# A change to a kernel

A Trainium2 kernel in Tile for eight cores. Each change is traced through the code before it is run; then its result is given, and at the end why.

## The inputs

From the reference program:

~~~python
D_MODEL = 1024
BATCH = 1
SEQ = 1024
DEPTH = 2
CTX_LEN = 256
GRID_W = 64
D_MIX = D_MODEL
NORM_EPS = 1e-6
A_WIDTH = D_MIX // 4
A_GROUPS = 4
A_CHUNK = 128
A_LN_EPS = 1e-5
B_HEADS = 4
B_HEAD_DIM = D_MIX // 16
B_WIDTH = B_HEADS * 2 * B_HEAD_DIM
B_QBLOCK = 128
ROPE_THETA = 10000.0
C_HEADS = 4
C_HEAD_DIM = D_MIX // 16
C_WIDTH = C_HEADS * C_HEAD_DIM
C_CONV = 5
C_CHUNK = 64
IN_SPLITS = [A_WIDTH] * 3 + [B_WIDTH] * 4 + [C_WIDTH] * 4 + [C_HEADS] * 4
D_IN = sum(IN_SPLITS)
IN_OFFSETS = [int(o) for o in np.cumsum(IN_SPLITS)[:-1]]
kernel_name = 'hybrid_gmlp_diffattn_gdn_prefix_block'
_drawn_inputs = setup_float32
def setup_float32(seed: int = 0) -> dict:
    key = jax.random.key(0)
    ks = jax.random.split(key, 20)
    f32 = jnp.float32
    nrm = lambda k, s: jax.random.normal(k, s, dtype=f32)
    dt = jnp.exp(jax.random.uniform(ks[17], (DEPTH, 2, C_HEADS), dtype=f32,
                                    minval=math.log(1e-3), maxval=math.log(1e-1)))
    return {
        'x': nrm(ks[0], (BATCH, SEQ, D_MODEL)),
        'c': nrm(ks[1], (BATCH, D_MODEL)),
        'ctx': nrm(ks[2], (BATCH, CTX_LEN, D_MODEL)),
        'c_ctx': nrm(ks[3], (D_MODEL,)),
        'w_ada': nrm(ks[4], (DEPTH, D_MODEL, 3 * D_MODEL)) * (0.5 * D_MODEL ** -0.5),
        'b_ada': nrm(ks[5], (DEPTH, 3 * D_MODEL)) * 0.02,
        'norm_w': 1.0 + 0.02 * nrm(ks[6], (DEPTH, D_MODEL)),
        'w_in': nrm(ks[7], (DEPTH, D_MODEL, D_IN)) * D_MODEL ** -0.5,
        'w_out': nrm(ks[8], (DEPTH, D_MIX, D_MODEL)) * D_MIX ** -0.5,
        'a_ln_w': 1.0 + 0.02 * nrm(ks[9], (DEPTH, A_WIDTH)),
        'a_ws': nrm(ks[10], (DEPTH, A_GROUPS, A_CHUNK, A_CHUNK)) * A_CHUNK ** -0.5,
        'a_bs': 1.0 + 0.02 * nrm(ks[11], (DEPTH, A_GROUPS, A_CHUNK)),
        'b_lam': nrm(ks[12], (DEPTH, 4, B_HEAD_DIM)) * 0.1,
        'b_subln_w': 1.0 + 0.02 * nrm(ks[13], (DEPTH, 2 * B_HEAD_DIM)),
        'c_conv_w': nrm(ks[14], (DEPTH, C_CONV, 3 * C_WIDTH)) * C_CONV ** -0.5,
        'c_a_log': jnp.log(jax.random.uniform(ks[15], (DEPTH, 2, C_HEADS), dtype=f32, minval=1.0, maxval=16.0)),
        'c_dt_bias': dt + jnp.log(-jnp.expm1(-dt)),
        'c_norm_w': 1.0 + 0.02 * nrm(ks[16], (DEPTH, C_HEAD_DIM)),
        'final_norm_w': 1.0 + 0.02 * nrm(ks[18], (D_MODEL,)),
    }
def setup_float32(seed=0):
    import zlib
    import numpy as np
    out = dict(_drawn_inputs(seed))
    spreads = {}
    factors = {'ctx': 2.696,
     'norm_w': 6.181,
     'a_ln_w': 8.0,
     'a_bs': 8.0,
     'b_lam': 8.0,
     'b_subln_w': 64.0,
     'c_a_log': 3.483,
     'c_norm_w': 64.0,
     'final_norm_w': 8.364,
     'c_dt_bias': 2.696}
    for name, (base, spread) in spreads.items():
        noise = np.random.default_rng([zlib.crc32(name.encode()), seed]).standard_normal(out[name].shape)
        drawn = base * np.exp(spread * noise) if base else spread * noise
        out[name] = __import__('jax').numpy.asarray(drawn.astype(out[name].dtype))
    for name, factor in factors.items():
        out[name] = (out[name] * factor).astype(out[name].dtype)
    return out
def setup_inputs():
    return {k: jnp.asarray(v).astype(jnp.bfloat16) for k, v in setup_float32(0).items()}
~~~

## The kernel

This version passes the check below. Parts that the changes do not touch are left out, as marked.

~~~python
import math
import numpy as np
import concourse.bass as bass
from concourse import mybir
dt = mybir.dt
A = mybir.AluOpType
F = mybir.ActivationFunctionType
X = mybir.AxisListType.X
F32, F16, BF = dt.float32, dt.float16, dt.bfloat16
AXES = ("core_a", "core_b", "hbm")
G8 = [list(range(8))]
YS = 64.0
NT = 10
GRP = [(0, 4), (4, 8), (8, 10)]
FB, FC, FY = 482, 320, 192
W32, W16 = 394, 1042
# ... lines 17 to 22 left out
def _tables():
# ... lines 24 to 39 left out
    n_ = np.arange(128)
    same = (n_[:, None] // 16) == (n_[None, :] // 16)
    for r in range(8):
# ... lines 43 to 54 left out
        f16[r, :, 384:512] = -(same & (ob_ < oa)).astype(np.float32)
        f16[r, :, 512:640] = -(~same & (ob_ < oa)).astype(np.float32)
        f16[r, :, 640:768] = same
        f16[r, :, 768:784] = (n_[:, None] % 16) == np.arange(16)[None, :]
        f16[r, :, 784 + p0] = -1.0 / 16
        f16[r, 64 + d * 4 + h, 912] = 1.0
        f16[r, 72 + d * 4 + h, 913] = 1.0
    return f32, f16
# ... lines 63 to 68 stand in the diff
    def mm(o, l, r, start=True, stop=True, **k):
        return PE.matmul(o, lhsT=l, rhs=r, start=start, stop=stop, **k)
    def tt(e, o, a, b, op):
        return e.tensor_tensor(out=o, in0=a, in1=b, op=op)
    def ts(e, o, a, s1, s2, op0, op1):
        return e.tensor_scalar(out=o, in0=a, scalar1=s1, scalar2=s2, op0=op0, op1=op1)
    def stt(e, o, a, s, b, op0, op1):
        return e.scalar_tensor_tensor(out=o, in0=a, scalar=s, in1=b, op0=op0, op1=op1)
    def bc(ap, ax, shape):
        return ap.unsqueeze(ax).to_broadcast(shape)
    with tc.sbuf_pool(name="cst", bufs=1) as cst, tc.sbuf_pool(name="wk", bufs=1) as wk, \
            tc.sbuf_pool(name="wk2", bufs=2) as wk2, \
            tc.psum_pool(name="pc", bufs=3) as pcp, tc.psum_pool(name="pd", bufs=1) as pdp, tc.psum_pool(name="pb", bufs=2) as pbp:
        def cp(shape=(128, 512), dtype=F32):
            return pcp.tile(list(shape), dtype, name="cps", tag="c")
        def dp(shape=(128, 512), dtype=F32):
            return pdp.tile(list(shape), dtype, name="dps", tag="d")
        def bp():
            return pbp.tile([128, 1024], F32, name="bps", tag="b")
        spid = S.partition_id()
# ... lines 89 to 106 stand in the diff
        def gate_on(t_, src):
            V.tensor_copy(t_, src)
        def load_stg(l, gate=None):
            wi = ins["w_in"][l].rearrange("(k p) c -> p k c", p=128)
            t_ = wk.tile([128, 8, 784], BF, name="stg", tag="stg")
            if gate is not None and l == 1:
                gate_on(t_[0:1, 0, 0:1], gate)
                gate_on(t_[0:1, 0, 768:769], gate)
            SY.dma_start(out=t_[:, 0:4, 0:768], in_=wi[:, 0:4, 2816:3584])
            SY.dma_start(out=t_[:, :, 768:784], in_=wi[:, :, 3840:3856])
            return t_
        def load_stg2(l, t_, gate):
            wi = ins["w_in"][l].rearrange("(k p) c -> p k c", p=128)
            gate_on(t_[0:1, 4, 0:1], gate)
            SY.dma_start(out=t_[:, 4:8, 0:768], in_=wi[:, 4:8, 2816:3584])
        def load_wb(l, gate=None):
            wi = ins["w_in"][l].rearrange("(k p) c -> p k c", p=128)
            t_ = wk.tile([128, 8, 1536], BF, name="WB", tag="WB")
            for a, b in ((0, 512), (512, 1024), (1024, 1536)):
                if gate is not None:
                    gate_on(t_[0:1, 0, a:a + 1], gate)
                SY.dma_start(out=t_[:, :, a:b], in_=wi[:, :, 768 + a:768 + b])
            return t_
        def load_wz(l, gate=None):
            wi = ins["w_in"][l].rearrange("(k p) c -> p k c", p=128)
            t_ = wk.tile([128, 8, 1536], BF, name="WZ", tag="WZ")
# ... lines 133 to 137 left out
        def load_wo(l, gate=None):
            t_ = wk.tile([128, 8, 1024], BF, name="Wo", tag="Wo")
# ... lines 140 to 143 left out
        stg = load_stg(0)
        S.dma_start(out=xs[1][:], in_=ins["ctx"][0, bass.ds(spid * 32, 32), :])
        t32 = cst.tile([128, W32], F32, name="t32")
        S.dma_start(out=t32[:], in_=tab32[bass.ds(spid, 1)][0])
        cs = t32[:, 0:256].rearrange("p (a b) -> p a b", b=128)
        id32, pcs = t32[:, 256:384], t32[:, 384:394]
        crow = cst.tile([20, 128], BF, name="crow")
# ... lines 151 to 153 left out
        for z in range(3):
            r0, c0 = (10, 0) if z == 2 else (0, 64 * z)
            SY.dma_start(out=crow[r0:r0 + 10, c0:c0 + 64], in_=cwi[:, bass.ds(hp * 64 + 256 * z, 64)])
        aldt = cst.tile([128, 2, 2, 8], BF, name="aldt")
        SY.dma_start(out=aldt[:, 0], in_=ins["c_a_log"][:, :, :].rearrange("l d h -> l (d h)").partition_broadcast(128))
        SY.dma_start(out=aldt[:, 1], in_=ins["c_dt_bias"][:, :, :].rearrange("l d h -> l (d h)").partition_broadcast(128))
        wsr = wk.tile([128, 2, 4, 128], BF, name="wsr", tag="GT")
        SY.dma_start(out=wsr[:], in_=ins["a_ws"][:, :, :, :].rearrange("l g i j -> i l g j"))
        wsrc = wk.tile([32, 4, 128], BF, name="wsrc", tag="AT")
        SY.dma_start(out=wsrc[:], in_=ins["a_ws"][0, :, bass.ds((pid % 4) * 32, 32), :].rearrange("g i j -> i g j"))
        bsb = wk.tile([128, 2, 2, 128], BF, name="bsb", tag="UW")
        bsc = wk.tile([128, 2, 32], BF, name="bsc", tag="Sa")
        for g in range(2):
            q = g * 64
            for l in range(2):
                SY.dma_start(out=bsb[q:q + 64, l], in_=ins["a_bs"][l, g:4:2, :].partition_broadcast(64))
# ... lines 170 to 179 stand in the diff
        V.memset(onesb[:], 1.0)
        ones16 = cst.tile([128, 128], F16, name="ones16")
        V.memset(ones16[:], 1.0)
        def rsqrt_(o, i, n, w):
            tt(P, o, i, mhalf[0:n, 0:w], A.pow)
        I32 = dt.int32
# ... lines 186 to 208 stand in the diff
            for j in range(3):
                for k in range(8):
                    mm(ps[:, 2 * j:2 * j + 2], wt[:, k, j * 128:(j + 1) * 128], cact[:, :, k], k == 0, k == 7)
            snd = cst.tile([128, 3, 2], F32, name="adas%d" % l)
            tt(V, snd[:], ps[:, 0:6].rearrange("p (a b) -> p a b", b=2), bc(vec[:, 32 + 3 * l:35 + 3 * l], 2, [128, 3, 2]), A.add)
            with tc.collective(replica_groups=G8, shared_outs=[ada[l][:]], sems=1) as cc:
                (s,) = cc.sems
                n = cc.remote_dma_broadcast_einops(ada[l][:].rearrange("p (r j) v -> p r (j v)", j=3), snd[:].rearrange("p j v -> p (j v)"), remote_sem=s, repeat="R p f -> S p R f")
                cc.wait_inc(s, n, acquire=[ada[l][:]])
            sc = cst.tile([128, 2, 8], F32, name="sc%d" % l)
            sh = cst.tile([128, 2, 8], F32, name="sh%d" % l)
            ga = cst.tile([128, 2, 8], F32, name="ga%d" % l)
            for v in range(2):
                stt(V, sc[:, v], ada[l][:, 8:16, v], 1.0, vec[:, 16 + 8 * l:24 + 8 * l], A.add, A.mult)
# ... lines 223 to 311 stand in the diff
            return d * (1 - 2 * p) + p if p < 2 else d * (11 - 2 * p) + p
        pe_c = [PE.snap(scan_c(pe_d, p) * 64) for p in range(NT)]
        dv_c = [V.snap(scan_c(dv_d, p) * 64) for p in range(NT)]
        for l in range(2):
            TOKS = [(0, 128)] + ([(128, 32)] if l == 0 else [])
            dqk, dv_ = dqks[l]
            sC = wk.tile([128, 8, FC], F16, name="sC", tag="sq")
# ... lines 319 to 334 left out
            with tc.collective(replica_groups=G8, shared_outs=[rC[:]], sems=1) as cc:
                (s,) = cc.sems
                n = cc.remote_dma_broadcast_einops(rC[:], sC[:], remote_sem=s, rearrange="R p S f -> S p R f")
                cc.wait_inc(s, n, acquire=[rC[:]])
            if l == 0:
                WZ = load_wz(0, rC[0:1, 0, 0:1])
# ... lines 341 to 344 left out
            for q in range(2):
                c0 = 512 * q
                o0 = 160 * q
# ... lines 348 to 377 left out
            with tc.collective(replica_groups=G8, shared_outs=[rB[:]], sems=1) as cc:
                (s,) = cc.sems
                n = cc.remote_dma_broadcast_einops(rB[:], sB[:], remote_sem=s, rearrange="R p S f -> S p R f")
# ... lines 381 to 410 left out
            x2 = wk.tile([128, NT, 192], F16, name="x2", tag="x2")
# ... lines 412 to 423 left out
            sq = wk.tile([128, NT, 128], F32, name="sq", tag="sq")
# ... lines 425 to 436 left out
            gh = wk.tile([128, 2, NT], BF, name="gh", tag="gh")
            V.tensor_copy(gh[:, 0], g[:])
            tt(V, gh[:, 1], g[:], gh[:, 0], A.subtract)
            gps = cp()
            for i_, m_ in enumerate((m16[:, 0], mgt, ones16[:])):
                mm(gps[:, i_ * NT:i_ * NT + NT], m_, gh[:, 0], True, False)
                mm(gps[:, i_ * NT:i_ * NT + NT], m_, gh[:, 1], False, True)
            ee = wk.tile([128, 48], F32, name="ee", tag="ee")
# ... lines 445 to 451 stand in the diff
                for a, b in GRP:
                    ps = cp()
                    n = (b - a) * 128
                    for c in range(a, b):
                        po = ps[:, (c - a) * 128:(c - a + 1) * 128]
                        for i_ in range(2):
                            if d_ is DT:
                                mm(po, gt[:, i_, c], mgt, i_ == 0, i_ == 1)
# ... lines 460 to 498 left out
            tt(P, Lo[:], Lm, bc(m16[:, 2], 1, [128, NT, 128]), A.mult)
            R = wk.tile([128, NT, 128], F16, name="R", tag="R")
            kd = wk.tile([128, NT, 64], F16, name="kd", tag="kd")
            qd = wk.tile([128, NT, 64], F16, name="qd", tag="qd")
            tt(P, R[:, :, 0:64], xv, bc(fvb, 2, sh64), A.mult)
            tt(P, R[:, :, 64:128], xk, bc(fkbg, 2, sh64), A.mult)
            tt(P, kd[:], xk, bc(fkd, 2, sh64), A.mult)
            tt(P, qd[:], xq, bc(fqd, 2, sh64), A.mult)
# ... lines 507 to 585 stand in the diff
                Tn = wk2.tile([128, NT, 16], F16, name="Tc", tag="Tc")
                tt(V, Tn[:], ps[:, 0:160].rearrange("p (c x) -> p c x", x=16), bc(ic16, 1, [128, NT, 16]), A.add)
                Tc = Tn
            T16 = wk.tile([128, NT, 128], F16, name="T16", tag="Z2")
            bde = m16[:, 3].rearrange("p (b x) -> p b x", x=16)
            for a, b in GRP:
                n = b - a
                tt(V, T16[:, a:b].rearrange("p c (b x) -> p c b x", x=16), Tc[:, a:b].unsqueeze(2).to_broadcast([128, n, 8, 16]), bde.unsqueeze(1).to_broadcast([128, n, 8, 16]), A.mult)
# ... lines 594 to 620 left out
            UW = wk.tile([128, NT, 128], F16, name="UW", tag="UW")
# ... lines 622 to 627 left out
            AT = wk.tile([64, NT * 64], F16, name="AT", tag="AT")
            Bm = wk.tile([64, NT * 64], F32, name="Bm", tag="Bm")
            GT = wk.tile([64, NT, 128], F16, name="GT", tag="GT")
# ... lines 631 to 665 left out
            S.copy(sY[:, :, 128:192], ps[:].rearrange("p (r f) -> p r f", f=64))
            if l == 0:
                ps = cp()
                for j in range(8):
                    c, q = j // 4, (j % 4) * 32
# ... lines 671 to 676 stand in the diff
            qz = wk.tile([128, 1280], F16, name="qz", tag="qz")
            ts(V, qz[:, 0:1024].rearrange("p (r n) -> p r n", n=128), rB[:, :, 0:128], pcs[:, 0:1], None, A.mult, A.bypass)
            if l == 0:
                ts(V, qz[:, 1024:1280].rearrange("p (r n) -> p r n", n=32), rB[:, :, 128:160], pcs[:, 0:1], None, A.mult, A.bypass)
            vtc = wk.tile([128, 256], F16, name="vtc", tag="vtc")
            V.tensor_copy(vtc[:].rearrange("p (r n) -> p r n", n=32), rB[:, :, 450:482])
            vx = wk.tile([128, 2, 129], F16, name="vx", tag="vx")
            V.memset(vx[:, :, 128:129], 1.0)
            ps = dp((128, 1024), F16)
            for t in range(2):
# ... lines 687 to 693 stand in the diff
                    qt = half * 4 + t
# ... lines 695 to 706 stand in the diff
                ps = dp()
                mm(ps[:], noh, dg[:].rearrange("p t n -> p (t n)"))
                qs = qz[:, half * 512:(half + 1) * 512]
                tt(V, qs, ps[:], qs, A.add)
                PT = PTa[:, half]
# ... lines 712 to 717 left out
                for grp in ((0, 1, 2), (3,)):
# ... lines 719 to 724 left out
                    rc = wk2.tile([128, 3], F32, name="rc", tag="rc")
                    V.reciprocal(rc[:, 0:n], pv[:, :, 128])
                    tt(V, sY[:, half * 4 + grp[0]:half * 4 + grp[0] + n, 0:128], pv[:, :, 0:128], bc(rc[:, 0:n], 2, [128, n, 128]), A.mult)
            if l == 0:
                qc = qz[:, 1024:1280]
# ... lines 730 to 739 stand in the diff
                ps = bp()
                for t in range(2):
                    mm(ps[:, t * 256:(t + 1) * 256], kz[:, 1024 + t * 128:1152 + t * 128], qc)
                PTc = wk.tile([128, 2, 256], F16, name="PTc", tag="PTc")
                S.activation(PTc[:].rearrange("p a q -> p (a q)"), ps[:, 0:512], F.Exp, scale=0.125)
                for grp in ((0, 1, 2), (3, 4, 5), (6, 7)):
                    n = len(grp)
                    ps = dp()
# ... lines 748 to 754 left out
            if l == 0:
                wada = wk.tile([128, 8, 384], BF, name="wada", tag="sq")
# ... lines 757 to 775 left out
            with tc.collective(replica_groups=G8, shared_outs=[r_[:] for r_, _ in sends], sems=1) as cc:
                (s,) = cc.sems
                n = 0
                for r_, s_ in sends:
                    n += cc.remote_dma_broadcast_einops(r_[:], s_[:], remote_sem=s, rearrange="R p S f -> S p R f")
                cc.wait_inc(s, n, acquire=[r_[:] for r_, _ in sends])
            if l == 0:
                stg = load_stg(1, rY[0:1, 0, 0:1])
                load_stg2(1, stg, rY[0:1, 0, 0:1])
                WB = load_wb(1, rY[0:1, 0, 0:1])
                WZ = load_wz(1, rY[0:1, 0, 0:1])
            for ti, (o0, n) in enumerate(TOKS):
                r_ = sends[ti][0]
                o6 = wk.tile([n, 768], F16, name="o6", tag="Z3" if ti == 0 else "Z5")
                stt(V, o6[:, 0:512].rearrange("p (h e) -> p h e", e=128), r_[:, 1:8:2, 0:128], nlam[0:n, l:l + 1], r_[:, 0:8:2, 0:128], A.mult, A.add)
                tt(V, o6[:, 512:768].rearrange("p (h e) -> p h e", e=64), r_[:, 0:8:2, 128:192], r_[:, 1:8:2, 128:192], A.add)
                sqb = wk.tile([n, 12, 64], F32, name="sqb", tag="sq" if ti == 0 else "kn")
                S.activation(sqb[:].rearrange("p h e -> p (h e)"), o6[:], F.Square)
                st = wk.tile([n, 32], F32, name="st", tag="st%d" % o0)
                V.tensor_reduce(out=st[:, 16:28], in_=sqb[:], axis=X, op=A.add)
                tt(V, st[:, 0:4], st[:, 16:24:2], st[:, 17:24:2], A.add)
# ... lines 797 to 811 stand in the diff
                sqx = wk.tile([128, 8, 160], BF, name="sqx", tag="UW")
                st = wk.tile([128, 4], F32, name="stx", tag="stx")
                V.memset(st[:], 1.0)
                rr = wk.tile([128, 160], F16, name="rr", tag="rr")
                hT = wk.tile([128, 8, 288], F16, name="hT", tag="hT")
                sc, sh, _ = adas[1]
                pss = cp()
                for v, (o0, w_) in enumerate(TOKS):
# ... lines 820 to 841 left out
                xT = x1
            else:
# ... lines 844 to 861 left out
                with tc.collective(replica_groups=G8, shared_outs=[fin[:]], sems=1) as cc:
                    (s,) = cc.sems
                    n = cc.remote_dma_broadcast_einops(fin[:], fo[:], remote_sem=s, repeat="R p f -> S p R f")
                    cc.wait_inc(s, n, acquire=[fin[:]])
                SY.dma_start(out=out[0].rearrange("(r p) f -> p r f", p=128), in_=fin[:])
~~~

## The check

Each version is built for the chip and then run in the instruction-level simulator with its race detector on. The run must end, and the outputs must be finite and agree with the reference within bounds. A version can fail by a data race, a semaphore race, a deadlock, NaN or inf, wrong values, a read of memory that it has not written, or a refusal by the build. The simulator fills memory that was never written with NaN and refuses most reads of bytes that still belong to an earlier tile. Tile gives a tile its slot at its first write; tiles of one tag take their slots in the order in which the code first writes them, while other ready work may be reordered; a deadlock over slots is found when the kernel is built. The race detector takes semaphore waits and drains, with what follows from them, as order. Queue order serves between TensorE's matmuls and transposes, except in the row-tile case below; on another engine it does not order a compute instruction's write after an earlier compute instruction's read, whatever the distance. It also counts as data races, when nothing orders them, two engines on one PSUM bank and 32-partition quadrant, reads included; two matmuls from different row tiles of one tiling mode into one bank and quadrant; and two Pool instructions in which different Q7 cores both read or both write the same 16 partitions, the cores being counted from each operand's start partition. A wait on an engine's compute instruction covers its earlier compute instructions. Most reads of SBUF or PSUM bytes last written under another tensor's name are refused, padding included.

## Change 1, to the kernel above

~~~diff
--- before.py
+++ after.py
@@ -63,6 +63,7 @@
 def kernel(tc, ins, outs):
     nc = tc.nc
     tab32, tab16 = [nc.inline_tensor(v, name="tab%d" % i) for i, v in enumerate(_tables())]
+    tabid = nc.inline_tensor(np.eye(128, dtype=np.float16), name="tabid")
     pid = nc.sync.partition_id()
     out = outs[0]
     V, S, P, PE, SY = nc.vector, nc.scalar, nc.gpsimd, nc.tensor, nc.sync
@@ -89,18 +90,23 @@
         rows = cst.tile([48, 128], BF, name="rows")
         V.memset(rows[:], 0.0)
         xs = [wk.tile([128, 1024], BF, name="x0", tag="fo"), wk.tile([32, 1024], BF, name="x1", tag="kn"), wk.tile([128, 1024], BF, name="x2", tag="gtrC")]
-        t16 = cst.tile([128, W16], F16, name="t16")
-        S.dma_start(out=t16[:], in_=tab16[bass.ds(spid, 1)][0])
+        ids = cst.tile([128, 128], F16, name="ids")
+        S.dma_start(out=ids[:], in_=tabid[:, :])
         SY.dma_start(out=rows[0:8, :], in_=ins["c"][0].rearrange("(k p) -> k p", p=128))
         SY.dma_start(out=rows[8:16, :], in_=ins["c_ctx"][:].rearrange("(k p) -> k p", p=128))
+        wada = wk.tile([128, 8, 384], BF, name="wada", tag="sq")
+        SY.dma_start(out=wada[:], in_=ins["w_ada"][0].rearrange("(k p) c -> p k c", p=128))
+        S.dma_start(out=xs[0][:], in_=ins["x"][0])
         SY.dma_start(out=rows[16:32, :], in_=ins["norm_w"][:, :].rearrange("l (k p) -> (l k) p", p=128))
         SY.dma_start(out=rows[32:38, :], in_=ins["b_ada"][:, :].rearrange("l (k p) -> (l k) p", p=128))
         SY.dma_start(out=rows[38:42, :], in_=ins["a_ln_w"][:, :].rearrange("l (k p) -> (l k) p", p=128))
-        wada = wk.tile([128, 8, 384], BF, name="wada", tag="sq")
-        SY.dma_start(out=wada[:], in_=ins["w_ada"][0].rearrange("(k p) c -> p k c", p=128))
-        S.dma_start(out=xs[0][:], in_=ins["x"][0])
+        SY.dma_start(out=rows[42:44, :], in_=ins["b_subln_w"][:, :])
+        SY.dma_start(out=rows[44:46, 0:64], in_=ins["c_norm_w"][:, :])
+        SY.dma_start(out=rows[44:46, 64:128], in_=ins["c_norm_w"][:, :])
         S.dma_start(out=xs[2][:], in_=ins["ctx"][0, bass.ds((spid // 4) * 128, 128), :])
-        id16, rot16, m16 = t16[:, 0:128], t16[:, 128:256], t16[:, 256:768].rearrange("p (a b) -> p a b", b=128)
+        t16 = cst.tile([128, W16], F16, name="t16")
+        S.dma_start(out=t16[:], in_=tab16[bass.ds(spid, 1)][0])
+        id16, rot16, m16 = ids[:], t16[:, 128:256], t16[:, 256:768].rearrange("p (a b) -> p a b", b=128)
         ic16, noh, gsel, mgt = t16[:, 768:784], t16[:, 784:912], t16[:, 912:914], t16[:, 914:1042]
         idb = cst.tile([128, 128], BF, name="idb")
         V.tensor_copy(idb[:], id16)
@@ -170,10 +176,6 @@
             SY.dma_start(out=bsc[q:q + 64], in_=ins["a_bs"][0, g:4:2, bass.ds((pid % 4) * 32, 32)].partition_broadcast(64))
         lamr = wk.tile([128, 2, 4, 64], BF, name="lamr", tag="kd")
         SY.dma_start(out=lamr[:], in_=ins["b_lam"][:, :, :].partition_broadcast(128))
-        wbr = wk.tile([128, 2, 128], BF, name="wbr", tag="Z3")
-        SY.dma_start(out=wbr[:], in_=ins["b_subln_w"][:, :].partition_broadcast(128))
-        wcr = wk.tile([128, 2, 64], BF, name="wcr", tag="Z4")
-        SY.dma_start(out=wcr[:], in_=ins["c_norm_w"][:, :].partition_broadcast(128))
         mhalf = cst.tile([128, 20], F32, name="mhalf")
         V.memset(mhalf[:], -0.5)
         onesb = cst.tile([128, 1], BF, name="onesb")
@@ -186,23 +188,13 @@
         def newton(o, i, n, w):
             b_ = wk2.tile([n, 4, w], F32, name="nwt", tag="nwt%d" % w)
             ii, y, t_, h_ = [b_[:, q_] for q_ in range(4)]
-            ts(V, ii.bitcast(I32), i.bitcast(I32), 1, None, A.logical_shift_right, A.bypass)
-            ts(V, y.bitcast(I32), ii.bitcast(I32), -1.0, float(0x5F3759DF), A.mult, A.add)
-            ts(V, h_, i, -0.5, None, A.mult, A.bypass)
+            ts(P, ii.bitcast(I32), i.bitcast(I32), 1, None, A.logical_shift_right, A.bypass)
+            ts(P, y.bitcast(I32), ii.bitcast(I32), -1.0, float(0x5F3759DF), A.mult, A.add)
+            ts(P, h_, i, -0.5, None, A.mult, A.bypass)
             for it in range(3):
-                tt(V, t_, y, y, A.mult)
-                tt(V, t_, t_, h_, A.mult)
-                stt(V, o if it == 2 else y, t_, 1.5, y, A.add, A.mult)
-        pt = cp((128, 1024), BF)
-        PE.transpose(pt[:, 0:48], rows[:], idb[0:48, 0:48])
-        vec = cst.tile([128, 48], F32, name="vec")
-        V.tensor_copy(vec[:], pt[:, 0:48])
-        th0 = cst.tile([128, 16], F32, name="th0")
-        S.activation(th0[:], vec[:, 0:16], F.Tanh, scale=0.5)
-        cact = cst.tile([128, 2, 8], F16, name="cact")
-        sil = cst.tile([128, 16], F32, name="sil")
-        stt(V, sil[:], th0[:], 1.0, vec[:, 0:16], A.add, A.mult)
-        ts(V, cact[:].rearrange("p a b -> p (a b)"), sil[:], 0.5, None, A.mult, A.bypass)
+                tt(P, t_, y, y, A.mult)
+                tt(P, t_, t_, h_, A.mult)
+                stt(P, o if it == 2 else y, t_, 1.5, y, A.add, A.mult)
         ada = [cst.tile([128, 24, 2], F32, name="ada%d" % l) for l in range(2)]
         def ada_layer(l, wt):
             ps = cp()
@@ -223,89 +215,100 @@
                 V.tensor_copy(sh[:, v], ada[l][:, 0:8, v])
                 ts(V, ga[:, v], ada[l][:, 16:24, v], YS, None, A.mult, A.bypass)
             return sc, sh, ga
-        adas = [ada_layer(0, wada), None]
-        load_stg2(0, stg, ada[0][0:1, 0, 0:1])
-        WB = load_wb(0, ada[0][0:1, 0, 0:1])
-        xT = wk.tile([128, 8, 160], BF, name="xT", tag="xT0")
-        ssx = cst.tile([128, 4], F32, name="ssx")
-        V.memset(ssx[:], 1.0)
-        junk = wk.tile([128, 1024], BF, name="junk", tag="x2")
-        hT = wk.tile([128, 8, 288], F16, name="hT", tag="hT")
-        rsx = cst.tile([128, 4], F32, name="rsx")
-        tps = {}
-        for i, o0 in ((0, 0), (2, 160)):
-            S.activation(junk[:], xs[i][:], F.Square, accum_out=ssx[:, i:i + 1])
-            ts(V, ssx[:, i:i + 1], ssx[:, i:i + 1], 1.0 / 1024, 1e-6, A.mult, A.add)
-            rsqrt_(rsx[:, i:i + 1], ssx[:, i:i + 1], 128, 1)
-            xn = wk.tile([128, 1024], F16, name="xn%d" % i, tag=("Dob", "R", "kz")[i])
-            ts(V, xn[:], xs[i][:], rsx[:, i:i + 1], None, A.mult, A.bypass)
-            ps = cp((128, 1024), F16)
+        ET = mybir.EngineType
+        with tc.manual_schedule(engines={ET.DVE, ET.PE, ET.Activation}):
+            pt = cp((128, 1024), BF)
+            PE.transpose(pt[:, 0:48], rows[:], idb[0:48, 0:48])
+            vec = cst.tile([128, 48], F32, name="vec")
+            V.tensor_copy(vec[:], pt[:, 0:48])
+            th0 = cst.tile([128, 16], F32, name="th0")
+            S.activation(th0[:], vec[:, 0:16], F.Tanh, scale=0.5)
+            cact = cst.tile([128, 2, 8], F16, name="cact")
+            sil = cst.tile([128, 16], F32, name="sil")
+            stt(V, sil[:], th0[:], 1.0, vec[:, 0:16], A.add, A.mult)
+            ts(V, cact[:].rearrange("p a b -> p (a b)"), sil[:], 0.5, None, A.mult, A.bypass)
+            xT = wk.tile([128, 8, 160], BF, name="xT", tag="xT0")
+            ssx = cst.tile([128, 4], F32, name="ssx")
+            V.memset(ssx[:], 1.0)
+            junk = wk.tile([128, 1024], BF, name="junk", tag="x2")
+            hT = wk.tile([128, 8, 288], F16, name="hT", tag="hT")
+            rsx = cst.tile([128, 4], F32, name="rsx")
+            tps = {}
+            for i, o0 in ((0, 0), (2, 160)):
+                S.activation(junk[:], xs[i][:], F.Square, accum_out=ssx[:, i:i + 1])
+                ts(V, ssx[:, i:i + 1], ssx[:, i:i + 1], 1.0 / 1024, 1e-6, A.mult, A.add)
+                rsqrt_(rsx[:, i:i + 1], ssx[:, i:i + 1], 128, 1)
+                xn = wk.tile([128, 1024], F16, name="xn%d" % i, tag=("Dob", "R", "kz")[i])
+                ts(V, xn[:], xs[i][:], rsx[:, i:i + 1], None, A.mult, A.bypass)
+                ps = cp((128, 1024), F16)
+                for k in range(8):
+                    PE.transpose(ps[:, k * 128:(k + 1) * 128], xn[:, k * 128:(k + 1) * 128], id16)
+                tps[i] = ps
+            adas = [ada_layer(0, wada), None]
+            load_stg2(0, stg, ada[0][0:1, 0, 0:1])
+            WB = load_wb(0, ada[0][0:1, 0, 0:1])
+            sc, sh, _ = adas[0]
+            hv = hT[:, :, 0:128]
+            tt(V, hv, tps[0][:].rearrange("p (k n) -> p k n", n=128), bc(sc[:, 0], 2, [128, 8, 128]), A.mult)
+            tt(V, hv, hv, bc(sh[:, 0], 2, [128, 8, 128]), A.add)
             for k in range(8):
-                PE.transpose(ps[:, k * 128:(k + 1) * 128], xn[:, k * 128:(k + 1) * 128], id16)
-            tps[i] = ps
-        sc, sh, _ = adas[0]
-        hv = hT[:, :, 0:128]
-        tt(V, hv, tps[0][:].rearrange("p (k n) -> p k n", n=128), bc(sc[:, 0], 2, [128, 8, 128]), A.mult)
-        tt(V, hv, hv, bc(sh[:, 0], 2, [128, 8, 128]), A.add)
-        for k in range(8):
-            S.activation(hT[:, k, 160:288], tps[2][:, k * 128:(k + 1) * 128], F.Identity, scale=sc[:, 1, k:k + 1], bias=sh[:, 1, k:k + 1])
-        dvp = V.snap(V.partition_id() % 4 * 32)
-        V.tensor_copy(hT[:, :, 128:160], hT[:, :, bass.ds(dvp + 160, 32)])
-        for i, n, o0 in ((0, 128, 0), (1, 32, 128)):
-            ps = cp((128, 1024), BF)
-            for k in range(8):
-                PE.transpose(ps[:, k * n:(k + 1) * n], xs[i][:, k * 128:(k + 1) * 128], idb[0:n, 0:n])
-            S.copy(xT[:, :, o0:o0 + n], ps[:, 0:8 * n].rearrange("p (k n) -> p k n", n=n))
-        pt = cp((128, 1024), BF)
-        PE.transpose(pt[:, 0:20], crow[:], idb[0:20, 0:20])
-        cw = cst.tile([128, 20], F32, name="cw")
-        V.tensor_copy(cw[:], pt[:, 0:20])
-        alf = cst.tile([128, 4, 8], F32, name="alf")
-        tt(V, alf[:], aldt[:].rearrange("p a l x -> p (a l) x"), bc(pcs[:, 1:9], 1, [128, 4, 8]), A.mult)
-        als = cst.tile([128, 4], F32, name="als")
-        V.tensor_reduce(out=als[:], in_=alf[:], axis=X, op=A.add)
-        nA = cst.tile([128, 2], F32, name="nA")
-        S.activation(nA[:], als[:, 0:2], F.Exp)
-        lmf = wk.tile([128, 2, 2, 64], F32, name="lmf", tag="qd")
-        tt(V, lmf[:], lamr[:, :, 0:4:2, :], lamr[:, :, 1:4:2, :], A.mult)
-        lms = cst.tile([128, 4], F32, name="lms")
-        V.tensor_reduce(out=lms[:], in_=lmf[:].rearrange("p a b c -> p (a b) c"), axis=X, op=A.add)
-        lme = cst.tile([128, 4], F32, name="lme")
-        S.activation(lme[:], lms[:], F.Exp)
-        nlam = cst.tile([128, 2], F32, name="nlam")
-        lin = [0.8 - 0.6 * math.exp(-0.3 * l) for l in range(2)]
-        wB = cst.tile([128, 2, 128], F32, name="wB")
-        wC = cst.tile([128, 2, 64], BF, name="wC")
-        law = cst.tile([128, 4], F32, name="law")
-        ts(V, law[:], vec[:, 38:42], 0.5 / YS, None, A.mult, A.bypass)
-        for l in range(2):
-            tt(V, nlam[:, l:l + 1], lme[:, 2 * l + 1:2 * l + 2], lme[:, 2 * l:2 * l + 1], A.subtract)
-            ts(V, nlam[:, l:l + 1], nlam[:, l:l + 1], -lin[l], None, A.add, A.bypass)
-            ts(V, wB[:, l], wbr[:, l], 0.5 * (1.0 - lin[l]) / YS, None, A.mult, A.bypass)
-            ts(V, wC[:, l], wcr[:, l], 0.5 / YS, None, A.mult, A.bypass)
-        bsf = cst.tile([128, 2, 2, 128], BF, name="bsf")
-        ts(V, bsf[:], bsb[:], 0.5 / YS, None, A.mult, A.bypass)
-        bscf = cst.tile([128, 2, 32], F32, name="bscf")
-        ts(V, bscf[:], bsc[:], 0.5 / YS, None, A.mult, A.bypass)
-        wsT = cst.tile([128, 2, 4, 128], BF, name="wsT")
-        wsTc = cst.tile([128, 4, 32], BF, name="wsTc")
-        pt = cp((128, 1024), BF)
-        for l in range(2):
+                S.activation(hT[:, k, 160:288], tps[2][:, k * 128:(k + 1) * 128], F.Identity, scale=sc[:, 1, k:k + 1], bias=sh[:, 1, k:k + 1])
+            dvp = V.snap(V.partition_id() % 4 * 32)
+            V.tensor_copy(hT[:, :, 128:160], hT[:, :, bass.ds(dvp + 160, 32)])
+            for i, n, o0 in ((0, 128, 0), (1, 32, 128)):
+                ps = cp((128, 1024), BF)
+                for k in range(8):
+                    PE.transpose(ps[:, k * n:(k + 1) * n], xs[i][:, k * 128:(k + 1) * 128], idb[0:n, 0:n])
+                S.copy(xT[:, :, o0:o0 + n], ps[:, 0:8 * n].rearrange("p (k n) -> p k n", n=n))
+            pt = cp((128, 1024), BF)
+            PE.transpose(pt[:, 0:20], crow[:], idb[0:20, 0:20])
+            cw = cst.tile([128, 20], F32, name="cw")
+            V.tensor_copy(cw[:], pt[:, 0:20])
+            alf = cst.tile([128, 4, 8], F32, name="alf")
+            tt(V, alf[:], aldt[:].rearrange("p a l x -> p (a l) x"), bc(pcs[:, 1:9], 1, [128, 4, 8]), A.mult)
+            als = cst.tile([128, 4], F32, name="als")
+            V.tensor_reduce(out=als[:], in_=alf[:], axis=X, op=A.add)
+            nA = cst.tile([128, 2], F32, name="nA")
+            S.activation(nA[:], als[:, 0:2], F.Exp)
+            lmf = wk.tile([128, 2, 2, 64], F32, name="lmf", tag="qd")
+            tt(V, lmf[:], lamr[:, :, 0:4:2, :], lamr[:, :, 1:4:2, :], A.mult)
+            lms = cst.tile([128, 4], F32, name="lms")
+            V.tensor_reduce(out=lms[:], in_=lmf[:].rearrange("p a b c -> p (a b) c"), axis=X, op=A.add)
+            lme = cst.tile([128, 4], F32, name="lme")
+            S.activation(lme[:], lms[:], F.Exp)
+            nlam = cst.tile([128, 2], F32, name="nlam")
+            lin = [0.8 - 0.6 * math.exp(-0.3 * l) for l in range(2)]
+            wz = cst.tile([128, 2, 6], F32, name="wz")
+            law = cst.tile([128, 4], F32, name="law")
+            ts(V, law[:], vec[:, 38:42], 0.5 / YS, None, A.mult, A.bypass)
+            for l in range(2):
+                tt(V, nlam[:, l:l + 1], lme[:, 2 * l + 1:2 * l + 2], lme[:, 2 * l:2 * l + 1], A.subtract)
+                ts(V, nlam[:, l:l + 1], nlam[:, l:l + 1], -lin[l], None, A.add, A.bypass)
+                ts(V, wz[:, l, 0:4], vec[:, 42 + l:43 + l].to_broadcast([128, 4]), 0.5 * (1.0 - lin[l]) / YS, None, A.mult, A.bypass)
+                ts(V, wz[:, l, 4:6], vec[:, 44 + l:45 + l].to_broadcast([128, 2]), 0.5 / YS, None, A.mult, A.bypass)
+            bsf = cst.tile([128, 2, 2, 128], BF, name="bsf")
+            ts(V, bsf[:], bsb[:], 0.5 / YS, None, A.mult, A.bypass)
+            bscf = cst.tile([128, 2, 32], F32, name="bscf")
+            ts(V, bscf[:], bsc[:], 0.5 / YS, None, A.mult, A.bypass)
+            wsT = cst.tile([128, 2, 4, 128], BF, name="wsT")
+            wsTc = cst.tile([128, 4, 32], BF, name="wsTc")
+            pt = cp((128, 1024), BF)
+            for l in range(2):
+                for g in range(4):
+                    PE.transpose(pt[:, (l * 4 + g) * 128:(l * 4 + g + 1) * 128], wsr[:, l, g, :], idb[:])
+            S.copy(wsT[:].rearrange("p l g i -> p (l g i)"), pt[:])
+            pt = cp((128, 1024), BF)
             for g in range(4):
-                PE.transpose(pt[:, (l * 4 + g) * 128:(l * 4 + g + 1) * 128], wsr[:, l, g, :], idb[:])
-        S.copy(wsT[:].rearrange("p l g i -> p (l g i)"), pt[:])
-        pt = cp((128, 1024), BF)
-        for g in range(4):
-            PE.transpose(pt[:, g * 32:(g + 1) * 32], wsrc[:, g, :], idb[0:32, 0:32])
-        S.copy(wsTc[:].rearrange("p g i -> p (g i)"), pt[:, 0:128])
-        dqks = []
-        for l in range(2):
-            dqk = wk.tile([128, 5, 128], F16, name="dqk", tag="dqk%d" % l)
-            dv_ = wk.tile([64, 5, 64], F16, name="dv_", tag="dv%d" % l)
-            for j in range(5):
-                ts(V, dqk[:, j], id16, cw[:, l * 5 + j:l * 5 + j + 1], None, A.mult, A.bypass)
-                ts(V, dv_[:, j], t16[0:64, 0:64], cw[0:64, 10 + l * 5 + j:11 + l * 5 + j], None, A.mult, A.bypass)
-            dqks.append((dqk, dv_))
+                PE.transpose(pt[:, g * 32:(g + 1) * 32], wsrc[:, g, :], idb[0:32, 0:32])
+            S.copy(wsTc[:].rearrange("p g i -> p (g i)"), pt[:, 0:128])
+            dqks = []
+            for l in range(2):
+                dqk = wk.tile([128, 5, 128], F16, name="dqk", tag="dqk%d" % l)
+                dv_ = wk.tile([64, 5, 64], F16, name="dv_", tag="dv%d" % l)
+                for j in range(5):
+                    ts(V, dqk[:, j], id16, cw[:, l * 5 + j:l * 5 + j + 1], None, A.mult, A.bypass)
+                    ts(V, dv_[:, j], ids[0:64, 0:64], cw[0:64, 10 + l * 5 + j:11 + l * 5 + j], None, A.mult, A.bypass)
+                dqks.append((dqk, dv_))
         pe_d = PE.snap(PE.partition_id() % 2)
         dv_d = V.snap(V.partition_id() % 2)
         def scan_c(d, p):
@@ -445,7 +448,7 @@
             S.activation(ee[:, 0:30], gps[:, 0:30], F.Exp)
             gt = wk.tile([128, 2, NT, 128], BF, name="gt", tag="gtrC")
             for i_ in range(2):
-                tt(V, gt[:, i_], bc(m16[:, 0], 1, [128, NT, 128]), bc(gh[:, i_], 2, [128, NT, 128]), A.mult)
+                tt(P, gt[:, i_], bc(m16[:, 0], 1, [128, NT, 128]), bc(gh[:, i_], 2, [128, NT, 128]), A.mult)
             DT = wk.tile([128, NT, 128], F16, name="DT", tag="Z5")
             D = wk.tile([128, NT, 128], F16, name="D", tag="Dob")
             for d_ in (DT, D):
@@ -507,79 +510,8 @@
             tt(P, D[:], D[:], bc(m16[:, 0], 1, [128, NT, 128]), A.mult)
             Igl = wk.tile([64, NT, 64], F32, name="Igl", tag="Igl")
             tt(P, Igl[:], bc(id32[0:64, 0:64], 1, [64, NT, 64]), bc(ee[0:64, 20:20 + NT], 2, [64, NT, 64]), A.mult)
-            yT = wk.tile([128, 8, 160], F16, name="yT", tag="yT")
-            uz = wk.tile([128, 2, 160], F32, name="uz", tag="uz")
-            zs = [wk.tile([n, 12, 64], F16, name="zs%d" % o0, tag="zs%d" % o0) for o0, n in TOKS]
-            def az_uz(t):
-                ps = cp()
-                for i_, c0 in ((0, 512), (160, 0)):
-                    for k in range(8):
-                        mm(ps[:, i_:i_ + 160], WZ[:, k, c0 + t * 128:c0 + (t + 1) * 128], hT[:, k, 0:160], k == 0, k == 7)
-                tha = wk2.tile([128, 160], F32, name="tha", tag="tha")
-                S.activation(tha[:], ps[:, 0:160], F.Tanh, scale=0.5)
-                stt(V, tha[:], tha[:], 1.0, ps[:, 0:160], A.add, A.mult)
-                tt(V, uz[:, t], tha[:], ps[:, 160:320], A.mult)
-            def az_v(q):
-                ps = cp()
-                h0 = 0 if q == 0 else 160
-                for k in range(8):
-                    mm(ps[:, 0:256], hT[:, k, h0:h0 + 128], WZ[:, k, 256:512], k == 0, k == 7)
-                st6 = wk2.tile([128, 6], F32, name="st6", tag="st6")
-                V.bn_stats(out=st6[:], in_=ps[:, 0:256])
-                mv = wk2.tile([128, 2], F32, name="mv", tag="mv")
-                V.bn_aggr(out=mv[:], in_=st6[:])
-                rv = wk2.tile([128, 2], F32, name="rv", tag="rv")
-                ts(V, rv[:, 0:1], mv[:, 1:2], 1e-5, None, A.add, A.bypass)
-                rsqrt_(rv[:, 1:2], rv[:, 0:1], 128, 1)
-                vln = wk2.tile([128, 256], F16, name="vln", tag="vln")
-                ts(V, vln[:], ps[:, 0:256], mv[:, 0:1], rv[:, 1:2], A.subtract, A.mult)
-                return vln
-            def az_mix(q, vln):
-                n = 128 if q == 0 else 32
-                ps = cp()
-                for g_ in range(4):
-                    q0 = (g_ % 2) * 64
-                    o0 = (g_ // 2) * 128
-                    rh = wsT[:, l, g_, :] if q == 0 else wsTc[:, g_, :]
-                    mm(ps[q0:q0 + 64, o0:o0 + n], vln[:, g_ * 64:(g_ + 1) * 64], rh)
-                for t in range(2):
-                    s1 = wk2.tile([128, 128], F32, name="s1", tag="s1")
-                    bb = bsf[:, l, t, :] if q == 0 else bscf[:, t, :]
-                    stt(V, s1[:, 0:n], ps[:, t * 128:t * 128 + n], law[:, 2 * l + t:2 * l + t + 1], bb, A.mult, A.add)
-                    o0 = 0 if q == 0 else 128
-                    tt(P, yT[:, t, o0:o0 + n], s1[:, 0:n], uz[:, t, o0:o0 + n], A.mult)
-            def az_z(ti, ci):
-                o0, n = TOKS[ti]
-                c0, w0 = ((768, 512), (1280, 256))[ci]
-                ps = cp()
-                for k in range(8):
-                    mm(ps[0:n, 0:w0], hT[:, k, o0:o0 + n], WZ[:, k, c0:c0 + w0], k == 0, k == 7)
-                thz = wk.tile([128, 512], F32, name="thz", tag="thz")
-                S.activation(thz[0:n, 0:w0], ps[0:n, 0:w0], F.Tanh, scale=0.5)
-                stt(V, thz[0:n, 0:w0], thz[0:n, 0:w0], 1.0, ps[0:n, 0:w0], A.add, A.mult)
-                if ci == 0:
-                    tt(P, zs[ti][:, 0:8].rearrange("p (h a) f -> p h (a f)", a=2), thz[0:n, 0:512].rearrange("p (h e) -> p h e", e=128), bc(wB[0:n, l], 1, [n, 4, 128]), A.mult)
-                else:
-                    tt(P, zs[ti][:, 8:12], thz[0:n, 0:256].rearrange("p (h e) -> p h e", e=64), bc(wC[0:n, l], 1, [n, 4, 64]), A.mult)
-            nq = 2 if l == 0 else 1
-            vl = {}
-            gaps = []
-            for q in range(nq):
-                gaps.append(lambda q=q: vl.__setitem__(q, az_v(q)))
-            for t in range(2):
-                gaps.append(lambda t=t: az_uz(t))
-            for q in range(nq):
-                gaps.append(lambda q=q: az_mix(q, vl[q]))
-            for ti in range(nq):
-                for ci in range(2):
-                    gaps.append(lambda ti=ti, ci=ci: az_z(ti, ci))
-            gaps = iter(gaps)
             Tc = None
             for it in range(15):
-                gap = next(gaps, None)
-                if gap is not None:
-                    with tc.high_priority(offset=-400):
-                        gap()
                 ps = cp()
                 for c in range(NT):
                     mm(ps[:, c * 16:(c + 1) * 16], M16[:, c], ic16 if it == 0 else Tc[:, c, :])
@@ -671,6 +603,71 @@
                     mm(ps[0:32, j * 64:(j + 1) * 64], GT[:, c, q:q + 32], Sa[:, c * 64:(c + 1) * 64], True, False)
                     mm(ps[0:32, j * 64:(j + 1) * 64], At[:, c, q:q + 32], UW[:, c, 0:64], False, True)
                 S.copy(sYc[:, :, 128:192], ps[0:32, :].rearrange("p (r f) -> p r f", f=64))
+            yT = wk.tile([128, 8, 160], F16, name="yT", tag="yT")
+            uz = wk.tile([128, 2, 160], F32, name="uz", tag="uz")
+            zsT = wk.tile([128, 6, 160], F16, name="zsT", tag="zsT")
+            NL = 160 if l == 0 else 128
+            def az_uz(t):
+                ps = dp()
+                for i_, c0 in ((0, 512), (160, 0)):
+                    for k in range(8):
+                        mm(ps[:, i_:i_ + NL], WZ[:, k, c0 + t * 128:c0 + (t + 1) * 128], hT[:, k, 0:NL], k == 0, k == 7)
+                tha = wk2.tile([128, 160], F32, name="tha", tag="tha")
+                S.activation(tha[:, 0:NL], ps[:, 0:NL], F.Tanh, scale=0.5)
+                stt(V, tha[:, 0:NL], tha[:, 0:NL], 1.0, ps[:, 0:NL], A.add, A.mult)
+                tt(V, uz[:, t, 0:NL], tha[:, 0:NL], ps[:, 160:160 + NL], A.mult)
+            def az_v(q):
+                ps = dp()
+                h0 = 0 if q == 0 else 160
+                for k in range(8):
+                    mm(ps[:, 0:256], hT[:, k, h0:h0 + 128], WZ[:, k, 256:512], k == 0, k == 7)
+                st6 = wk2.tile([128, 6], F32, name="st6", tag="st6")
+                V.bn_stats(out=st6[:], in_=ps[:, 0:256])
+                mv = wk2.tile([128, 2], F32, name="mv", tag="mv")
+                V.bn_aggr(out=mv[:], in_=st6[:])
+                rv = wk2.tile([128, 2], F32, name="rv", tag="rv")
+                ts(V, rv[:, 0:1], mv[:, 1:2], 1e-5, None, A.add, A.bypass)
+                rsqrt_(rv[:, 1:2], rv[:, 0:1], 128, 1)
+                vln = wk2.tile([128, 256], F16, name="vln", tag="vln")
+                ts(V, vln[:], ps[:, 0:256], mv[:, 0:1], rv[:, 1:2], A.subtract, A.mult)
+                return vln
+            def az_mix(q, vln):
+                n = 128 if q == 0 else 32
+                ps = dp()
+                for g_ in range(4):
+                    q0 = (g_ % 2) * 64
+                    o0 = (g_ // 2) * 128
+                    rh = wsT[:, l, g_, :] if q == 0 else wsTc[:, g_, :]
+                    mm(ps[q0:q0 + 64, o0:o0 + n], vln[:, g_ * 64:(g_ + 1) * 64], rh)
+                for t in range(2):
+                    s1 = wk2.tile([128, 128], F32, name="s1", tag="s1")
+                    bb = bsf[:, l, t, :] if q == 0 else bscf[:, t, :]
+                    stt(V, s1[:, 0:n], ps[:, t * 128:t * 128 + n], law[:, 2 * l + t:2 * l + t + 1], bb, A.mult, A.add)
+                    o0 = 0 if q == 0 else 128
+                    tt(P, yT[:, t, o0:o0 + n], s1[:, 0:n], uz[:, t, o0:o0 + n], A.mult)
+            def az_z(g_):
+                ps = dp()
+                for i_ in range(3):
+                    c0 = 768 + (3 * g_ + i_) * 128
+                    for k in range(8):
+                        mm(ps[:, i_ * NL:(i_ + 1) * NL], WZ[:, k, c0:c0 + 128], hT[:, k, 0:NL], k == 0, k == 7)
+                thz = wk.tile([128, 480], F32, name="thz", tag="thz")
+                S.activation(thz[:, 0:3 * NL], ps[:, 0:3 * NL], F.Tanh, scale=0.5)
+                stt(V, thz[:, 0:3 * NL], thz[:, 0:3 * NL], 1.0, ps[:, 0:3 * NL], A.add, A.mult)
+                tt(P, zsT[:, 3 * g_:3 * g_ + 3, 0:NL], thz[:, 0:3 * NL].rearrange("p (t n) -> p t n", n=NL), bc(wz[:, l, 3 * g_:3 * g_ + 3], 2, [128, 3, NL]), A.mult)
+            nq = 2 if l == 0 else 1
+            vl = {}
+            gaps = []
+            for q in range(nq):
+                gaps.append(lambda q=q: vl.__setitem__(q, az_v(q)))
+            for t in range(2):
+                gaps.append(lambda t=t: az_uz(t))
+            for q in range(nq):
+                gaps.append(lambda q=q: az_mix(q, vl[q]))
+            for g_ in range(2):
+                gaps.append(lambda g_=g_: az_z(g_))
+            for gap in gaps:
+                gap()
             kz = wk.tile([128, 1280], F16, name="kz", tag="kz")
             ts(V, kz[:, 0:1024].rearrange("p (r n) -> p r n", n=128), rB[:, :, 160:288], pcs[:, 0:1], pcs[:, 9:10], A.mult, A.add)
             ts(V, kz[:, 1024:1280].rearrange("p (r n) -> p r n", n=32), rB[:, :, 288:320], pcs[:, 0:1], pcs[:, 9:10], A.mult, A.add)
@@ -687,7 +684,8 @@
                 PE.transpose(ps[:, t * 128:(t + 1) * 128], vtc[:, t * 128:(t + 1) * 128], id16)
             S.copy(vx[:, :, 0:128], ps[:, 0:256].rearrange("p (t e) -> p t e", e=128))
             vt = lambda t: rB[:, t, 320:449] if t < 8 else vx[:, t - 8, :]
-            mx = wk.tile([128, 16], F32, name="mx", tag="mx")
+            mx = wk.tile([128, 8], F32, name="mx", tag="mx")
+            mx3 = wk.tile([128, 8, 3], F32, name="mx3", tag="mx3")
             PTa = wk.tile([128, 2, NT, 512], F16, name="PTa", tag="WB")
             for half in range(2):
                 for t in range(4):
@@ -695,12 +693,13 @@
                     ps = bp()
                     for n_ in range(2):
                         mm(ps[:, n_ * 512:(n_ + 1) * 512], qz[:, qt * 128:(qt + 1) * 128], kz[:, n_ * 512:(n_ + 1) * 512])
-                    V.tensor_reduce(out=mx[:, qt:qt + 1], in_=ps[:], axis=X, op=A.max)
+                        V.tensor_reduce(out=mx3[:, qt, n_:n_ + 1], in_=ps[:, n_ * 512:(n_ + 1) * 512], axis=X, op=A.max)
                 ps = bp()
                 for t in range(4):
                     mm(ps[:, t * 256:(t + 1) * 256], qz[:, (half * 4 + t) * 128:(half * 4 + t + 1) * 128], kz[:, 1024:1280])
-                V.tensor_reduce(out=mx[:, 8 + half * 4:12 + half * 4], in_=ps[:].rearrange("p (t n) -> p t n", n=256), axis=X, op=A.max)
-                tt(V, mx[:, half * 4:half * 4 + 4], mx[:, half * 4:half * 4 + 4], mx[:, 8 + half * 4:12 + half * 4], A.max)
+                for t in (0, 2):
+                    V.tensor_reduce(out=mx3[:, half * 4 + t:half * 4 + t + 2, 2], in_=ps[:, t * 256:(t + 2) * 256].rearrange("p (t n) -> p t n", n=256), axis=X, op=A.max)
+                V.tensor_reduce(out=mx[:, half * 4:half * 4 + 4], in_=mx3[:, half * 4:half * 4 + 4], axis=X, op=A.max)
                 dg = wk2.tile([128, 4, 128], BF, name="dg", tag="dg")
                 for t in range(4):
                     ts(V, dg[:, t], idb[:], mx[:, half * 4 + t:half * 4 + t + 1], None, A.mult, A.bypass)
@@ -730,10 +729,10 @@
                 ps = bp()
                 for t in range(2):
                     mm(ps[:, t * 256:(t + 1) * 256], qc[:, t * 128:(t + 1) * 128], kz[:, 1024:1280])
-                V.tensor_reduce(out=mx[:, 8:10], in_=ps[:, 0:512].rearrange("p (t n) -> p t n", n=256), axis=X, op=A.max)
+                V.tensor_reduce(out=mx3[:, 0:2, 0], in_=ps[:, 0:512].rearrange("p (t n) -> p t n", n=256), axis=X, op=A.max)
                 dg = wk2.tile([128, 4, 128], BF, name="dg", tag="dg")
                 for t in range(2):
-                    ts(V, dg[:, t], idb[:], mx[:, 8 + t:9 + t], None, A.mult, A.bypass)
+                    ts(V, dg[:, t], idb[:], mx3[:, t, 0:1], None, A.mult, A.bypass)
                 ps = dp()
                 mm(ps[:, 0:256], noh, dg[:, 0:2].rearrange("p t n -> p (t n)"))
                 tt(V, qc, ps[:, 0:256], qc, A.add)
@@ -797,15 +796,13 @@
                 ts(V, st[:, 0:4], st[:, 0:4], 1.0 / 128, 1e-6, A.mult, A.add)
                 ts(V, st[:, 4:8], st[:, 24:28], 1.0 / 64, 1e-6, A.mult, A.add)
                 rsqrt_(st[:, 8:16], st[:, 0:8], n, 8)
-                oz = wk.tile([n, 768], F16, name="oz", tag="Z4" if ti == 0 else "Z2")
-                tt(V, oz[:], o6[:], zs[ti][:].rearrange("p h f -> p (h f)"), A.mult)
                 yt = wk.tile([n, 768], F16, name="yt", tag="R" if ti == 0 else "Z0")
-                tt(V, yt[:, 0:512].rearrange("p (h e) -> p h e", e=128), oz[:, 0:512].rearrange("p (h e) -> p h e", e=128), bc(st[:, 8:12], 2, [n, 4, 128]), A.mult)
-                tt(V, yt[:, 512:768].rearrange("p (h e) -> p h e", e=64), oz[:, 512:768].rearrange("p (h e) -> p h e", e=64), bc(st[:, 12:16], 2, [n, 4, 64]), A.mult)
+                tt(V, yt[:, 0:512].rearrange("p (h e) -> p h e", e=128), o6[:, 0:512].rearrange("p (h e) -> p h e", e=128), bc(st[:, 8:12], 2, [n, 4, 128]), A.mult)
+                tt(V, yt[:, 512:768].rearrange("p (h e) -> p h e", e=64), o6[:, 512:768].rearrange("p (h e) -> p h e", e=64), bc(st[:, 12:16], 2, [n, 4, 64]), A.mult)
                 ps = cp((128, 1024), F16)
                 for k in range(6):
                     PE.transpose(ps[:, k * n:(k + 1) * n], yt[:, k * 128:(k + 1) * 128], id16[0:n, 0:n])
-                S.copy(yT[:, 2:8, o0:o0 + n], ps[:, 0:6 * n].rearrange("p (k n) -> p k n", n=n))
+                tt(V, yT[:, 2:8, o0:o0 + n], ps[:, 0:6 * n].rearrange("p (k n) -> p k n", n=n), zsT[:, :, o0:o0 + n], A.mult)
             if l == 0:
                 x1 = wk.tile([128, 8, 160], F32, name="x1", tag="xT1")
                 xs1 = wk.tile([128, 8, 160], F16, name="xs1", tag="Z1")
~~~

### Trace

**1. The hunks.**
- Setup: adds `tabid` and `ids`. `t16` now loads after x, and `id16` becomes `ids[:]`. The `wada` load (tag "sq") moves up. `rows` 42:46 receive `b_subln_w` and `c_norm_w` twice.
- `wbr` (tag Z3) and `wcr` (tag Z4) go.
- `newton` moves from V to P.
- The prologue enters `tc.manual_schedule` for DVE, PE and Activation, with the x square, normalise and transpose before `ada_layer(0)`. `wB`/`wC` become `wz [128,2,6]`, and `dv_` reads `ids`.
- `gt` products move from V to P.
- The gap closures leave the `Tc` loop and run after `sYc`. They use `dp()` (one slot) instead of `cp()`, and z is made transposed as `zsT [128,6,160]`.
- `mx` shrinks to 8 columns; `mx3 [128,8,3]` takes the partial maxima.
- `oz` goes. `yt` is scaled `o6`, and the evacuation multiplies by `zsT`.

**2. Identity.** `ids` is filled by `S.dma_start(out=ids[:], in_=tabid[:, :])`, a whole [128,128] fp16 tile holding `np.eye(128)`. Readers are `idb`, every `id16`, and `ids[0:64, 0:64]`. All bytes come from that DMA under that name. `t16` is still loaded whole before `noh`, `gsel`, `mgt` and `m16` are read. Closed.

**3. Does every vec column have a writer?** `V.memset(rows[:], 0.0)` covers 48 rows, and the DMAs then cover 0:8, 8:16, 16:32, 32:38, 38:42, 42:44 and 44:46. `b_subln_w` is (2,128), exactly rows 42:44. `c_norm_w` is (2,64), written at columns 0:64 and 64:128. The transpose gives vec column 42+l = subln weight by partition, and 44+l = norm weight repeated every 64. The reads `vec[:, 42 + l:43 + l]` and `vec[:, 44 + l:45 + l]` match. Closed.

**4. PSUM slots in the manual prologue.** Tag "c" has three slots. First writes in code order: `pt` (slot 0), `tps[0]` (1), `tps[2]` (2), then the `ada_layer` `ps`, which needs a free slot. `pt`'s only reader is `V.tensor_copy(vec[:], pt[:, 0:48])`, ahead of everything else on DVE in the manual block, so slot 0 frees.

Could the fixed order deadlock while `tps` is held? The ada matmuls need `cact` and `wada`. `cact` is written before the loop; `wada` is a DMA without a gate. `snd` reads `ps`, the collective sends, and `sc`/`sh` follow. `hv` then frees `tps[0]`, and the eight Identity activations free `tps[2]`. The next `cp()` for xT can take the ada slot. No held tile waits on a later PE instruction. What engine the collective's wait sits on is not printed, but its code position is before its readers in either case.

**5. The prologue's other waits.** `rsqrt_` runs on Pool, which is outside the manual set. Per trip: Square on ACT, `ts` on V, pow on P, `xn` on V, transposes on PE, a chain in one direction. `mhalf` is set earlier. The gates `load_stg2` and `load_wb` need only `ada[0]`, already waited for, and write `stg` and a fresh "WB" slot. V gates write element 0 of each slice before the DMA that covers it. Closed.

**6. newton on Pool.** The lines that call it are left out, so whether `i` or `o` could lie in PSUM cannot be read. Its own tile `b_` is SBUF from `wk2`. All operands of `b_` start at partition 0, so each Q7 core keeps its own 16 partitions. The integer step `y = -ii + 0x5F3759DF` goes through fp32 on either engine, and three iterations follow. Whether the builder accepts a 32-bit `logical_shift_right` or `scalar_tensor_tensor` on Pool: the Trainium skill does not say. This stays an open risk.

**7. gt on Pool.** `tt(P, gt[:, i_], bc(m16[:, 0]...), bc(gh[:, i_]...))` reads `t16` and `gh`, both SBUF, and writes SBUF. No PSUM operand, so the skill's GPSIMD PSUM rule is respected. The mask is presumably 0/1, so the BF product would be the BF value. Consumers are PE matmuls, ordered by Tile.

**8. The closures on `dp()`.** One slot, tag "d". `az_v(0)`: 8 matmuls into 0:256, `bn_stats`, rsqrt on Pool, then `vln` as last reader. Its release needs no other "d" tile. `az_v(1)` comes next, then `az_uz(0)`, `az_uz(1)`, the mixes and two `az_z`. Each ends its reads inside the call. `vl[0]` and `vl[1]` are live together until the mixes, and `vln` has two slots. `s1` has two slots and P frees them. No circular hold.

**9. Columns and zero regions.** In l=0, NL=160: `az_z` writes 0:160, 160:320, 320:480 in fp32, 1920 bytes, inside the 2 KiB bank. Group 2's `start` clears the bank's bits, yet group 1 is already finished, so data survives; the PSUM page says bits, not data, are cleared. In l=1, NL=128: ends at 384. `az_uz` writes 0:128 and 160:288, and reads `ps[:, 160:160 + NL]`. No unwritten column is read. `uz` 128:160 is read only by `az_mix(1)`, which runs only for l=0.

**10. Values of z.** Old z columns 768:1280 (B) and 1280:1536 (C) equal `768 + (3 * g_ + i_) * 128` for blocks 0..5. Partition p of blocks 0..3 is element p of a 128-wide head, weighted by column 42+l with `0.5 * (1.0 - lin[l]) / YS`. Blocks 4,5 hold two 64-wide heads, weighted by the doubled column. After transposing `yt`, block k column n is the same feature and token. Product o6·r·z·w is unchanged. The row-wise rsqrt is applied before the transpose, where tokens are partitions. Correct.

**11. The evacuation.** `tt(V, yT[:, 2:8, o0:o0 + n], ps..., zsT..., A.mult)` has one PSUM input, within the VectorE limit, and writes SBUF. Shapes are [128,6,128] and [128,6,32]; l=1 has only the first. `zsT` columns 0:NL are written by P through `zsT[:, 3 * g_:3 * g_ + 3, 0:NL]`, g_=0,1 covering all six blocks.

**12. Maxima.** Trip half=0, t=0: matmul n_=0 fills bank 0 of the two-bank `ps`; `mx3[:, 0, 0:1]` reduces it while n_=1 writes bank 1, a different bank. Last qt=7 is written at half=1. The context part: t=0 reduces 0:512 to `mx3[:, 0:2, 2]`, t=2 reduces 512:1024 to `mx3[:, 2:4, 2]`. The final reduce reads [128,4,3], all twelve written. The l==0 branch reuses `mx3[:, 0:2, 0]` after those reads, and Tile orders the overwrite. `mx3[:, t, 0:1]` is a [128,1] scalar. Same maximum as before.

**13. Removed buffers and space.** Dropped: zs0 and zs128 (1536 bytes each), `wB` 1024, `wC` 256. Added: `zsT` 1920, `ids` 256, `mx3` 96, `wz` 48. The total shrinks. Tags Z3 and Z4 lose early users, which only removes waits. WZ and `hT` for l=1 are rewritten after the closures in code order, and slot release covers those reads.

**14. Weighing.** Step 4's fixed order closes by `V.tensor_copy(vec[:], pt[:, 0:48])`; the riskiest new access, the transposed z read at evacuation, closes by the `zsT` write in `az_z`. What remains open is step 6, legality on Pool, and the manual block's treatment of the collective. No printed line shows a fault, so the forecast is a pass.

Verdict before the run: it passes the check (chance of passing: 70 in 100).

### Result

The version was refused by the build.

~~~text
AssertionError: tensor_scalar on nc.gpsimd: op0=logical_shift_right and op1=bypass must each be one of bypass, add, subtract, mult, max, min, is_equal, is_gt, is_ge, is_le, is_lt, the Pool engine's TENSOR_SCALAR op set (neuron-cc: NCC_IXCG966 "Instruction engine check failed (Pool)"; a bit-vector op pair is a Vector-engine-only form there, NCC_IBIR766). not_equal and the bit-vector ops run on nc.vector.tensor_scalar; divide, pow, mod and abs_max on neither engine's tensor_scalar
~~~

## Trying a fix

Step 6 left this open. The message refuses `ts(P, ii.bitcast(I32), ..., A.logical_shift_right, A.bypass)`: the shift is outside Pool's TENSOR_SCALAR set and runs on `nc.vector`. Only that line returns to V; the other printed Pool `ts` lines in `newton` use `mult`, `add` and `bypass`, all listed.

~~~diff
--- before.py
+++ after.py
@@ -189,5 +189,5 @@
             b_ = wk2.tile([n, 4, w], F32, name="nwt", tag="nwt%d" % w)
             ii, y, t_, h_ = [b_[:, q_] for q_ in range(4)]
-            ts(P, ii.bitcast(I32), i.bitcast(I32), 1, None, A.logical_shift_right, A.bypass)
+            ts(V, ii.bitcast(I32), i.bitcast(I32), 1, None, A.logical_shift_right, A.bypass)
             ts(P, y.bitcast(I32), ii.bitcast(I32), -1.0, float(0x5F3759DF), A.mult, A.add)
             ts(P, h_, i, -0.5, None, A.mult, A.bypass)
~~~

The shift runs on the engine the message names, as before the change, and Tile orders Pool's read of `ii` behind it. The rest of `newton` stays on Pool. The refused line came first in `newton`, so a refusal of `scalar_tensor_tensor` on Pool, or of a PSUM operand passed by a left-out caller, may still be hidden. No space or slot count changes. The first of these weighs most. Chance of passing: 60 in 100.

The patched version was refused by the build.

~~~text
ValueError: I-844: Engine Pool is invalid for TensorScalarPtr instruction. Must be DVE. A scalar_tensor_tensor runs only on the Vector engine (DVE), and the compiler refuses the program. Use nc.vector.scalar_tensor_tensor
~~~

### A second try, on top of the first

The first fault is gone: the build no longer names the shift. Another that it hid now shows. The message says that `scalar_tensor_tensor` runs only on the Vector engine, and I-844 names Pool. The change made the last line of the `newton` loop `stt(P, o if it == 2 else y, t_, 1.5, y, A.add, A.mult)`, and the helper `stt` calls `e.scalar_tensor_tensor`. Each of the three trips issues one. No other printed line passes `P` to `stt`. A repair that keeps the iteration on Pool has to give (t_ + 1.5) * y in forms that Pool takes. The earlier message lists `add` and `bypass` for Pool's `tensor_scalar`, and printed lines use `tt(P, ..., A.mult)`. Splitting the line in two keeps the iteration on Pool; a return to V would undo more of the change.

~~~diff
--- before.py
+++ after.py
@@ -195,5 +195,6 @@
                 tt(P, t_, y, y, A.mult)
                 tt(P, t_, t_, h_, A.mult)
-                stt(P, o if it == 2 else y, t_, 1.5, y, A.add, A.mult)
+                ts(P, t_, t_, 1.5, None, A.add, A.bypass)
+                tt(P, o if it == 2 else y, t_, y, A.mult)
         ada = [cst.tile([128, 24, 2], F32, name="ada%d" % l) for l in range(2)]
         def ada_layer(l, wt):
~~~

Both new lines use listed or already used Pool forms. `t_` is rewritten at the start of the next trip, so adding 1.5 in place loses nothing, and the product is the same up to rounding. No tile or byte is added. What remains is a PSUM operand from a left-out caller, the integer line `y` on Pool, and the manual order of the prologue, none of which a run has yet cleared. Chance of passing: 71 in 100.

The patched version passed the check.

The run confirms that the shift on `V` and the split product build and pass the check; the patched version was not run on a chip. The patch cures both refusals. It gives up one Pool line of `newton`, while the integer `A.mult`, `A.add` line and the iteration stay on Pool. The calls of `newton` are left out, so their operands remain unread. No printed place needs the same mend.

## Why change 1 failed

Pool takes fewer ALU ops and instruction forms than VectorE. By the first message, bit-vector ops such as shifts belong to `nc.vector.tensor_scalar`. By the second, the fused two-op form with a second tensor exists only on VectorE. Before the change both lines ran on `V`, which protected them.

On a chip. The build refuses this version, so no program exists and nothing reaches a chip.

The trace in hindsight. Step 6 reached the right question and named both forms that the build refused, then left them as an open risk. Step 14 listed that risk and still forecast a pass, on the ground that no printed line showed a fault. The lack of a visible fault did not settle what the builder accepts.

The printed code held a warning: the kernel already used Pool for `A.mult` and `A.pow` in `tensor_tensor`, yet kept the shift and every printed `stt` on `V`. The first try moved only the shift, although step 6 had named `scalar_tensor_tensor` beside it, and its forecast kept that as the main risk.

The figures of step 13 are right, but it left out the 32 bytes saved on `mx` and the 128 saved on `thz`. The total still shrinks.

To carry over. When a change moves an instruction from VectorE to Pool, check each ALU op and instruction form against what Pool accepts, not only the operand's memory: the messages exclude shifts and other bit-vector ops from Pool's `tensor_scalar`, and `scalar_tensor_tensor` from Pool altogether.
